# A change to a kernel

A Trainium2 kernel in raw Bass. Each change is traced through the code before it is run; then its result is given, and at the end why.

## The inputs

From the reference program:

~~~python
D_MODEL = 1024
BATCH = 1
SEQ = 512
DEPTH = 2
D_MIX = D_MODEL
W_CONV = D_MIX // 4
W_GLA = D_MIX // 4
W_MLA = D_MIX // 4
W_CFM = D_MIX // 4
SC_WIDTH = 3
GLA_HEADS = 4
GLA_DV = W_GLA // GLA_HEADS
GLA_DK = GLA_DV // 2
GLA_LOWRANK = 16
GLA_TAU = 16.0
GLA_CHUNK = 64
MLA_HEADS = 4
MLA_V_DIM = W_MLA // MLA_HEADS
MLA_NOPE = 64
MLA_ROPE = 32
MLA_Q_RANK = 256
MLA_KV_RANK = 128
ROPE_BASE = 10000.0
Q_BLOCK = 128
CFM_WIDTH = 31
D_FF = 2816
FFN_CONV_WIDTH = 3
DN_ALPHA = (2.0 * DEPTH) ** 0.25
DN_BETA = (8.0 * DEPTH) ** -0.25
EPS = 1e-5
SPLIT_SIZES = (
    W_CONV, W_CONV, W_CONV,
    GLA_HEADS * GLA_DK, GLA_HEADS * GLA_DK, W_GLA, W_GLA,
    GLA_LOWRANK, GLA_LOWRANK,
    MLA_Q_RANK, MLA_KV_RANK, MLA_ROPE,
    2 * W_CFM,
)
D_IN = sum(SPLIT_SIZES)
DEPTH_2 = 1
CTX_LEN = 256
GRID_W = 64
MIX_W = 2 * D_MODEL
SSD_HEADDIM = 64
SSD_W = 3 * MIX_W // 4
SSD_HEADS = SSD_W // SSD_HEADDIM
SSD_GROUPS = 4
SSD_HPG = SSD_HEADS // SSD_GROUPS
SSD_STATE = 128
def setup_inputs(seed=0):
    out = dict(first_inputs(seed))
    for name, value in second_inputs(seed + 1).items():
        if name != "x":
            out[name + "_2"] = value
    return out
def setup_inputs(seed=0):
    import zlib
    import numpy as np
    out = dict(_drawn_inputs(seed))
    spreads = {}
    factors = {'b_gla_a': 8.0,
     'g_gla_head': 6.704,
     'g_mla_q': 6.305,
     'g_mla_kv': 4.272,
     'g_cfm_ln': 5.17,
     'b_cfm_ln': 4.92,
     'g_branch': 3.417,
     'ctx_2': 7.158,
     'c_ctx_2': 8.0,
     'b_mod_2': 2.88,
     'norm1_w_2': 5.312,
     'norm2_w_2': 3.384,
     'conv_b_2': 21.996,
     'd_skip_2': 35.232,
     'ssd_norm_w_2': 6.205,
     'pool_scale_2': 2.799,
     'router_b_2': 6.975,
     'b1_2': 24.877,
     'b2_2': 64.0,
     'final_norm_w_2': 8.148}
    for name, (base, spread) in spreads.items():
        noise = np.random.default_rng([zlib.crc32(name.encode()), seed]).standard_normal(out[name].shape)
        drawn = base * np.exp(spread * noise) if base else spread * noise
        out[name] = jnp.asarray(drawn.astype(out[name].dtype))
    for name, factor in factors.items():
        out[name] = (out[name] * factor).astype(out[name].dtype)
    return out
~~~

## The kernel

This version passes the check below. Parts that the changes do not touch are left out, as marked.

~~~python
from contextlib import ExitStack
import numpy as np
import concourse.bass as bass
from concourse import mybir
P = 128
T = 512
TB = T // P
D = 1024
KD = D // P
DEPTH = 2
D_FF = 2816
KF = D_FF // P
HEADS = 4
DK = 32
DV = 64
NOPE = 64
ROPE = 32
MIX = 256
SCORE_SCALE = (NOPE + ROPE) ** -0.5
SUB = 16
NSUB = P // SUB
CFM_TAPS = 31
FFN_TAPS = 3
GLA_TAU = 16.0
GRID_W = 64
GRID_ROWS = T // GRID_W
POOL_WINDOWS = (2, 4, 8, 16)
POOL_PAD = max(POOL_WINDOWS) // 2
CTX = 256
CB = CTX // P
NB = TB + CB
GROUPS = 4
HPG = 6
SSD_HEADS = GROUPS * HPG
HEAD_W = 64
SSD_W = SSD_HEADS * HEAD_W
GW = HPG * HEAD_W
XC = SSD_W // P
SSD_TAPS = 5
DT_W = 2 * SSD_HEADS
EXPERTS = 32
TOP_K = 4
SPLITS = 6
MOE_TILES = 3 * KD
NSPLIT = 3
ACT_SLOTS = 9
ROWS_X = 2 * T
NO_LOGIT = -3e38
# ... lines 49 to 54 stand in the diff
EPS = 1e-5
EPS2 = 1e-6
RING = 8
TILE = 1024
TWO_PI = 2.0 * np.pi
WORK = 26016
ROUNDER = float(1.5 * 2 ** 23)
F32 = mybir.dt.float32
F32R = mybir.dt.float32r
I32 = mybir.dt.int32
ALU = mybir.AluOpType
ACT = mybir.ActivationFunctionType
AX = mybir.AxisListType.X
COMMON_COLS = [("ln_in_g", 8), ("ln_in_b", 8)]
LAYER_COLS = [("sc_w", 6), ("gla_b", 2), ("gla_head_g", 2), ("mla_q_g", 2), ("mla_kv_g", 1), ("cfm_w", 62),
              ("cfm_g", 2), ("cfm_b", 2), ("branch_g", 8), ("ln1_g", 8), ("ln1_b", 8),
              ("ffn_w", 3 * 2 * KF), ("ln2_g", 8), ("ln2_b", 8)]
BLOCK2_COLS = [("cond", 16), ("b_mod", 48), ("norm1_w", 8), ("norm2_w", 8), ("final_w", 8),
               ("conv_w", SSD_TAPS * (XC + 2 * GROUPS)), ("conv_b", XC + 2 * GROUPS), ("ssd_norm_w", XC), ("pool_scale", 4)]
ROWS = [("dt_bias", DT_W), ("a_log", DT_W), ("d_skip", SSD_HEADS), ("router_b", EXPERTS)]
CONST_COLS = [("ident", P), ("ones", P), ("ones_d", P), ("ones_mix", P), ("heads64", P), ("upto", P), ("after", P),
              ("inv_freq", 1), ("eps", 1), ("sin_sign", 1), ("eps2", 1), ("before", P), ("from", P), ("pool_share", len(POOL_WINDOWS) * GRID_W)]
def offsets(spec, start=0):
    out, at = {}, start
    for name, n in spec:
        out[name] = (at, n)
        at += n
    return out, at
COMMON_AT, at_ = offsets(COMMON_COLS)
LAYER_AT, LAYER_N = offsets(LAYER_COLS)
BLOCK2_AT, BLOCK2_N = offsets(BLOCK2_COLS, at_ + DEPTH * LAYER_N)
NCOLS = BLOCK2_N
ROW_AT, NROWS = offsets(ROWS)
CONST_AT, NCONST = offsets(CONST_COLS)
PROJ = ["a0", "a1", "gate0", "gate1", "misc", "ckv", "cq0", "cq1", "q", "k",
        "b0", "b1", "c0", "c1", "h0", "h1", "gg0", "gg1"]
SLOT = {n: i for i, n in enumerate(PROJ)}
GV_TILE = 10
BESIDE_AT = {0: "c0", 2: "h0", 4: "c1", 6: "h1", 8: "b0", 10: "b1", 12: "k"}
PADS_STEP = 8
DECAY_STEP = 1
class Count:
    def __init__(self, key, found, prefix=()):
        self.key, self.found, self.prefix, self.n = key, found, prefix, 0
    def note(self, *name):
        self.found[self.prefix + name] = (self.key, self.n)
    def up(self, *names):
        self.n += 1
        for name in names:
            self.note(*name)
        return 1
    def all_but(self, last):
        return max(self.n - last, 0)
    def close(self):
        self.found[("per_turn", self.key)] = (self.key, self.n)
def build(nc, io, marks, found):
    with ExitStack() as ctx:
        def sb(name, shape, dt=F32):
            return ctx.enter_context(nc.sbuf_tensor("sb_" + name, shape, dt))
        def sem(name):
            return ctx.enter_context(nc.semaphore(name))
        pe_done, act_done, dve_done = sem("pe_done"), sem("act_done"), sem("dve_done")
        moe_pe_done, moe_act_done, moe_dve_done = sem("moe_pe_done"), sem("moe_act_done"), sem("moe_dve_done")
        moe_pool_done = sem("moe_pool_done")
        pool_done = sem("pool_done")
        s_iota = sem("iota_loaded")
        s_bias = sem("expert_biases_loaded")
        s_zero = sem("token_rows_cleared")
        s_rows = sem("token_rows_stored")
        s_got = sem("block_rows_gathered")
        s_put = sem("block_outputs_added")
        s_sum = sem("expert_sums_loaded")
        s_hi = sem("weight_hi_made")
        s_lo = sem("weight_lo_made")
        s_freed = sem("weight_parts_used")
        sems = {"pe": pe_done, "act": act_done, "dve": dve_done, "pool": pool_done}
        s_in = sem("inputs_loaded")
        s_out = sem("output_stored")
        s_ctx = sem("context_loaded")
        s_x = [sem(f"x_part{i}_loaded") for i in range(4)]
        s_pos = sem("positions_and_rows_loaded")
        s_const = sem("constants_loaded")
        s_res = sem("residual_moved")
        s_used = sem("weight_tile_used")
        s_tile = [sem(f"weight_slot{r}_loaded") for r in range(RING)]
        bank_pairs = [ctx.enter_context(nc.psum_tensor(f"bank{i}", [P, 1024], F32)) for i in range(4)]
        banks = [bank_pairs[i // 2][:, i % 2 * 512:(i % 2 + 1) * 512] for i in range(8)]
        x_rows = nc.dram_tensor("x_rows", (ROWS_X, D), F32, kind="Internal").ap()
        y_rows = nc.dram_tensor("y_rows", (ROWS_X, D), F32, kind="Internal").ap()
        residual = nc.dram_tensor("residual", (P, KD * T), F32, kind="Internal").ap()
        cols = sb("cols", [P, NCOLS])
        consts = sb("consts", [P, NCONST])
        ring = sb("ring", [P, RING, TILE])
        hT = sb("hT", [P, KD, T])
        x_at = -(-nc.sbuf_base // 32) * 32
        xT = sb("xT", [P, KD, T])
        sq = sb("sq", [P, KD, T])
        rows_sb = sb("rows", [P, NROWS])
# ... lines 153 to 158 stand in the diff
        padc_at = -(-nc.sbuf_base // 32) * 32
        padc = sb("padc", [P, 2, T + CFM_TAPS - 1])
        pads_at = -(-nc.sbuf_base // 32) * 32
        pads = sb("pads", [P, 2, T + 2])
        work_at = -(-nc.sbuf_base // 32) * 32
        work = sb("work", [P, WORK])
        def const(name):
            a, n = CONST_AT[name]
            return consts[:, a:a + n]
        def col(l, name, i=0):
            a = COMMON_AT[name][0] if l is None else at_ + l * LAYER_N + LAYER_AT[name][0]
            return cols[:, a + i:a + i + 1]
        def col2(name, i=0, n=1):
            a = BLOCK2_AT[name][0] + i
            return cols[:, a:a + n]
        def row(name):
            a, n = ROW_AT[name]
            return rows_sb[:, a:a + n]
        place = [0]
        def region(n):
            place[0] += n
            assert place[0] <= WORK, place
            return work[:, place[0] - n:place[0]]
        def rows(n, t=T):
            return region(n * t).rearrange("p (c t) -> p c t", t=t)
        def parts(name, n, t):
            region(n * t)
            return nc.alloc_sbuf_tensor_at(name, [P, n, t], F32R, offset=work_at + 4 * (place[0] - n * t))
        proj = rows(len(PROJ))
        vtok = rows(TB, MIX)
        mixer_start = place[0]
        kc = rows(HEADS)
        qc = rows(HEADS)
        vmla = rows(TB, MIX)
        score = rows(2)
        probs = rows(2)
        pos_i = probs[:, 0, :].bitcast(I32)
        probs_t = region(2 * TB * T).rearrange("p (r s t) -> p r s t", s=TB, t=T)
        negmax, rsum = region(16), region(16)
        turned_at = place[0]
        turned = rows(2)
        place[0] = turned_at
        qdiag = region(2 * HEADS * T).rearrange("p (d j n) -> p d j n", d=2, j=TB)
# ... lines 202 to 243 left out
        yoffs = [a[:, i, 0:GW] for a in (turn_tables, rstd) for i in range(2)]
        rs_tok = sb("rs_tok", [P, TB])
        probe = sb("probe", [P, 1])
# ... lines 247 to 254 left out
        sumsq = sb("sumsq", [P, TB])
# ... lines 256 to 319 left out
        def when(*name):
            return marks[name][1] if marks is not None else 1
# ... lines 322 to 335 left out
        def _(sp):
            sp.dma_start(consts[:], io["consts"]).then_inc(s_const, 16)
            for i in range(4):
                sp.dma_start(xT[:, 2 * i:2 * i + 2, :],
                             io["x"].rearrange("p (k t) -> p k t", t=T)[:, 2 * i:2 * i + 2, :]).then_inc(s_x[i], 16)
            sp.dma_start(cols[:], io["cols"]).then_inc(s_in, 16)
            sp.dma_start(pos_i[64:128, :], io["positions"].to_broadcast([64, T])).then_inc(s_pos, 16)
            sp.dma_start(rows_sb[:], io["rows"].to_broadcast([P, NROWS])).then_inc(s_pos, 16)
            n_tiles = io["wstream"].shape[0]
            for n in range(n_tiles):
                if n >= RING:
                    sp.wait_ge(s_used, n + 1 - RING)
                sp.dma_start(ring[:, n % RING, :], io["wstream"][tile_at(n)]).then_inc(s_tile[n % RING], 16)
                if n == RING + 1:
                    sp.wait_ge(dve_done, when("zeros"))
                    zeros = padc[:].rearrange("p a t -> p (a t)")[:, 0:D]
                    sp.dma_start(x_rows[T:, :].rearrange("(g p) d -> p g d", p=P),
                                 zeros.unsqueeze(1).to_broadcast([P, ROWS_X // P - TB, D])).then_inc(s_zero, 16)
            def load(e, t, signal, count):
                if t < 2 * KD:
                    src = io["w1"][bass.ds(e * KD + t % KD, 1)].rearrange("a p n -> p (a n)")
                    src = src[:, t // KD * TILE:(t // KD + 1) * TILE]
                else:
                    src = io["w2"][bass.ds(e * KD + t - 2 * KD, 1)].rearrange("a p n -> p (a n)")
                sp.wait_ge(signal, count)
                sp.dma_start(ring[:, t % RING, :], src).then_inc(s_tile[t % RING], 16)
            for t in range(RING):
                load(0, t, s_used, n_tiles + t + 1 - RING)
            for b in range(TB):
                sp.wait_ge(act_done, when("h2_row", b, 1))
            sp.dma_start(x_rows[0:T, :].rearrange("(b p) d -> p b d", p=P), h2[:]).then_inc(s_rows, 16)
            for t in range(RING, MOE_TILES):
                load(0, t, s_lo, t + 1 - RING)
            sp.wait_ge(dve_done, when("table"))
            last = blocks_but_last(sp)
            with sp.Fori(0, last) as i:
                e = sp.value_load(table[0:1, 0, bass.ds(i + 1, 1)], min_val=0, max_val=EXPERTS - 1)
                for t in range(MOE_TILES):
                    load(e, t, s_lo, i * MOE_TILES + (MOE_TILES + t + 1 - RING))
            sp.wait_ge(s_put, last * 16 + 16)
            for b in range(TB):
                sp.dma_start(h2[:, b, :], y_rows[b * P:(b + 1) * P, :]).then_inc(s_sum, 16)
            sp.wait_ge(dve_done, when("normed", ("final",), KD - 1))
            sp.dma_start(io["out"].rearrange("p (k t) -> p k t", t=T), xT[:]).then_inc(s_out, 16)
# ... lines 380 to 397 stand in the diff
            pool.wait_ge(pe_done, when("full", "yt", MIXED_ORDER[-1]))
            pool.dma_start(iota, io["iota"]).then_inc(s_iota, 16)
            for half in range(2):
                for at, name, n in ((0, "b1", 2 * D), (2 * D, "b2", D)):
                    pool.dma_start(biases_raw[half * 32:half * 32 + 32, at:at + n], io[name]).then_inc(s_bias, 16)
            nc.gpsimd.iota(slot_row, pattern=[[P, TB]], base=T, channel_multiplier=1,
                           allow_small_or_imprecise_dtypes=True).then_inc(pool_done, did.up())
            nc.gpsimd.iota(token_row, pattern=[[P, TB]], base=-T, channel_multiplier=1,
                           allow_small_or_imprecise_dtypes=True).then_inc(pool_done, did.up(("token_row",)))
            pool.wait_ge(pool_done, did.n)
            for i in range(P // EXPERTS):
                r = slice(i * EXPERTS, (i + 1) * EXPERTS)
                nc.gpsimd.tensor_copy(idents[r, :], const("ident")[r, r]).then_inc(pool_done, did.up(("idents",)))
            pool.wait_ge(pool_done, did.n)
            pool.wait_ge(pe_done, when("full", "out2", KD - 1))
            nc.gpsimd.tensor_copy(sel, idents[:, 0:1].to_broadcast([P, P])).then_inc(pool_done,
                did.up(("first_sel",)))
            def gather():
                nc.gpsimd.indirect_dma_start(out=block_rows, out_offset=None, in_=x_rows[:, :],
                    in_offset=bass.IndirectOffsetOnAxis(ap=idx_next, axis=0)).then_inc(s_got, 16)
            pool.wait_ge(dve_done, when("table"))
            def after(turn_did, n, *waits):
                for signal, count in waits:
                    pool.wait_ge(signal, count)
                nc.gpsimd.tensor_tensor(passed[:, n:n + 1], slot_row[:, 0:1], slot_row[:, 0:1], ALU.add).then_inc(
                    moe_pool_done, turn_did.up())
            def pick_slots(turn_did, mark, j, e):
                nc.gpsimd.tensor_copy(slots, iota[:, bass.ds(j * P, P)]).then_inc(mark, turn_did.up())
                nc.gpsimd.tensor_copy(rank_e.unsqueeze(2), rank[:, :, bass.ds(e, 1)]).then_inc(mark, turn_did.up())
                nc.gpsimd.tensor_copy(picks_e[:], picks[:, :, bass.ds(e, 1), :].bitcast(F32).rearrange(
                    "p b e c -> p b (e c)")).then_inc(mark, turn_did.up())
            def block_of(i, ahead):
                e = pool.value_load(table[0:1, 0, bass.ds(i + ahead, 1)], min_val=0, max_val=EXPERTS - 1)
                return e, pool.value_load(table[0:1, 1, bass.ds(i + ahead, 1)], min_val=0, max_val=TB - 1)
            e, j = block_of(0, 1)
            pool.wait_ge(dve_done, when("picks_e"))
            pick_slots(did, pool_done, j, e)
            pool.wait_ge(pool_done, did.n)
            for b in range(TB):
                nc.gpsimd.tensor_scalar(pick[:, b, :], slots, rank_e[:, b:b + 1], None,
                    ALU.is_equal).then_inc(pool_done, did.up(("second_pick",)))
            pool.wait_ge(act_done, when("first_meta_kept"))
            nc.gpsimd.tensor_tensor(row_next, meta[:, 0:1], slot_row[:, 0:1], ALU.add).then_inc(pool_done, did.up())
            nc.gpsimd.tensor_tensor(gate_next, meta[:, 1:2], meta[:, 2:3], ALU.add).then_inc(pool_done, did.up())
            pool.wait_ge(pool_done, did.n)
            nc.gpsimd.tensor_copy(idx_next, row_next).then_inc(pool_done, did.up(("first_route",)))
            pool.wait_ge(pool_done, did.n)
# ... lines 445 to 447 left out
            def route(i, more):
                turn_did = Count("pool", found, ("moe" if more else "moe_last",))
# ... lines 450 to 452 left out
                if more:
# ... lines 454 to 471 left out
                    nc.gpsimd.tensor_copy(sel, idents[:, bass.ds(e, 1)].to_broadcast([P, P])).then_inc(
# ... lines 473 to 483 left out
        def _(pe):
            did = Count("pe", found)
            state = {"kept": None, "job": 0, "tile": 0, "pending": 0, "stream": 0, "mod": 0}
            holder = [None] * 8
            def bank(*name):
# ... lines 489 to 495 left out
                found[("bank",) + name] = ("bank", b)
# ... lines 497 to 504 left out
            def loaded(index):
                n = state["tile"]
                state["tile"] += 1
                found[("tile", n)] = ("tile", index)
# ... lines 509 to 515 left out
            def modulation(c):
# ... lines 517 to 522 left out
                for at, slot, n in ((0, first, whole), (whole, 0, 4 - whole)):
                    if n == 0:
                        continue
                    for k in range(KD):
                        j = k % 4
                        mm(out[32 * j:32 * j + 2, at * P:(at + n) * P].rearrange("p (i m) -> p i m", m=P),
                           csil[:, 2 * k:2 * k + 2], ring[:, slot:slot + n, k * P:(k + 1) * P], k < 4, k >= 4,
# ... lines 530 to 590 left out
            for l in range(DEPTH):
                in_layer = state["stream"]
                project(l, "ckv", ready=("norm_out", ("in",) if l == 0 else ("ln2", l - 1)))
# ... lines 594 to 627 left out
                def keep_bank(b, *name):
# ... lines 629 to 632 left out
                    found[("bank",) + name] = ("bank", b)
# ... lines 634 to 715 left out
                for m in range(KD):
# ... lines 717 to 722 left out
                    if m > 0:
                        running("mean", ("ln1", l), xT, m - 1, ("norm_in", ("ln1", l)))
                running("mean", ("ln1", l), xT, KD - 1, ("norm_in", ("ln1", l)))
                norm(("ln1", l), xT, 0, KD, ones_d)
                first = state["stream"]
                def split_tile(t):
                    kind, a, b = FFN_SEQ[t]
                    found[("split", l, t)] = ("tile", state["tile"])
# ... lines 731 to 758 left out
                def up(t, c, v):
                    hi, lo = split_tile(t)
                    pe.wait_ge(dve_done, when("w_lo", l, t))
                    out = bank("up", l, c, v)
                    for k in range(KD):
                        three(out, hi, lo, h_hi, h_lo, k, k, k == 0, k == KD - 1,
                              *(("up", l, c, v) if k == KD - 1 else ()))
                    did.note("split_used", l, t)
                    used()
# ... lines 768 to 780 left out
                for t, (kind, a, b) in enumerate(FFN_SEQ):
# ... lines 782 to 789 left out
                    if kind == "down":
                        if a == FFN_PARTS - 1 and b > 0:
                            running("mean", ("ln2", l), xT, b - 1, ("norm_in", ("ln2", l)))
                        if l == DEPTH - 1 and (a, b) == (FFN_PARTS - 1, CTX_VAR):
                            norm(("ctx1",), None, 0, KD, ones_d, center=False, width=CTX)
                state["stream"] = first + 2 * KF + 3 * KD
                running("mean", ("ln2", l), xT, KD - 1, ("norm_in", ("ln2", l)))
                if l == DEPTH - 1:
                    state["job"] += 1
                norm(("ln2", l), xT, 0, KD, ones_d)
            assert state["mod"] == MOD_CHUNKS
            for k in range(KD):
                running("var", ("x1",), sq, k, ("square", ("x1",)))
# ... lines 803 to 811 left out
            columns(("dt_of", "x"), w, lambda k: xT[:, k, :], 64, T, ("norm_out", ("x1",)))
# ... lines 813 to 900 left out
            def bank_in(b, *name):
# ... lines 902 to 904 left out
                found[("bank",) + name] = ("bank", b)
# ... lines 906 to 942 left out
            for half in range(2):
                outs = [bank_in(4 * half + j, "out2", 4 * half + j) for j in range(4)]
                for i, k in enumerate(MIXED_ORDER):
                    if i % 8 == 0:
                        assert state["tile"] % 4 == 0
                        found[("out2_tiles", half, i // 8)] = ("tile", state["tile"])
# ... lines 949 to 976 left out
            pe.wait_ge(pool_done, when("idents"))
# ... lines 978 to 1035 left out
            pe.wait_ge(pool_done, when("second_pick"))
            def expert_block(i, more):
                turn_did = Count("pe", found, ("moe" if more else "moe_last",))
# ... lines 1039 to 1073 left out
                for k in range(3):
                    product(2 * KD + k, act_hi, act_lo, banks[4:6], k)
                if more:
                    pe.wait_ge(moe_act_done, in_turn(i, "meta_kept", more=more))
                act_turned(1)
                if more:
                    pe.wait_ge(s_got, i * 16 + 16)
                    x_turned(0).then_inc(moe_pe_done, turn_did.up(("x_t", 0)))
                product(2 * KD + 3, act_hi, act_lo, banks[4:6], 3)
                if more:
                    x_turned(1).then_inc(moe_pe_done, turn_did.up(("x_t", 1)))
                pe.wait_ge(moe_dve_done, in_turn(i, "act_lo", 1, more=more))
                for k in range(4, KD):
                    product(2 * KD + k, act_hi, act_lo, banks[4:6], k)
                if more:
                    turn_did.close()
            last = blocks_but_last(pe)
            with pe.Fori(0, last) as i:
                expert_block(i, True)
            expert_block(last, False)
            pe.wait_ge(dve_done, when("last_rows"))
            state["job"] = 0
            for m in range(KD):
                out = bank("sums", m)
                if m % 4 == 0:
                    pe.wait_ge(moe_act_done, in_turn(last, "y_kept", m // 4, more=False))
                mm(out[:], y_slot[:, m * P:(m + 1) * P], last_rows, True, False)
                if m == 0:
                    pe.wait_ge(s_sum, 16 * TB)
                for b in range(TB):
                    mm(out[:, b * P:(b + 1) * P], h2[:, b, m * P:(m + 1) * P], ident, False, b == TB - 1,
                       *(("sums", m) if b == TB - 1 else ()))
                if m >= 2:
                    running("var", ("final",), sq, m - 2, ("square", ("final",)))
            for k in (KD - 2, KD - 1):
                running("var", ("final",), sq, k, ("square", ("final",)))
        @block.scalar
        def _(act):
            did = Count("act", found)
            norms = []
            def deviation(tag, eps="eps", width=T, scale=1.0, out=None):
                if out is None:
# ... lines 1116 to 1121 stand in the diff
                act.wait_ge(act_done, did.n)
                nc.scalar.activation(out, bank_of("var", tag)[:, 0:width], ACT.Sqrt, bias=const(eps),
                    scale=scale).then_inc(act_done, did.up(("free", "var", tag), ("deviation", tag)))
            def layer_norm(tag, src, n):
                act.wait_ge(act_done, did.n)
                for k in range(n):
                    act.wait_ge(dve_done, when("centred", tag, k))
                    nc.scalar.activation(sq[:, k, :], src[:, k, :], ACT.Square).then_inc(act_done, did.up(("square",
                        tag, k)))
                deviation(tag)
            def shifted(tag, src, dst, n, bcol, func=ACT.Identity):
                act.wait_ge(act_done, did.n)
                for k in range(n):
                    act.wait_ge(dve_done, when("normed", tag, k))
                    nc.scalar.activation(dst[:, k, :], src[:, k, :], func, bias=bcol(k)).then_inc(act_done,
                        did.up(("norm_out", tag, k)))
            act.wait_ge(s_const, 16)
            act.wait_ge(s_in, 16)
            nc.scalar.activation(csil[:], col2("cond", 0, 16), ACT.Silu).then_inc(act_done, did.up(("csil",)))
            layer_norm(("in",), xT, KD)
            shifted(("in",), xT, hT, KD, lambda k: col(None, "ln_in_b", k))
            act.wait_ge(dve_done, when("angles"))
            act.wait_ge(act_done, did.n)
            nc.scalar.activation(sin_t[64:128, :], sin_t[64:128, :], ACT.Sin).then_inc(act_done, did.up())
            act.wait_ge(act_done, did.n)
            nc.scalar.activation(cos_t[64:128, :], cos_t[64:128, :], ACT.Sin).then_inc(act_done, did.up(("sines",)))
            for l in range(DEPTH):
                def keep(name, func=ACT.Copy, **kw):
                    act.wait_ge(pe_done, when("full", "proj", l, name))
                    act.wait_ge(act_done, did.n)
                    nc.scalar.activation(proj[:, SLOT[name], :], bank_of("proj", l, name)[:], func,
                        **kw).then_inc(act_done, did.up(("free", "proj", l, name), ("proj", l, name)))
                for i, name in enumerate(("ckv", "cq0", "cq1")):
                    tag, k = (("kv", l), 0) if i == 0 else (("q", l), i - 1)
                    act.wait_ge(pe_done, when("full", "proj", l, name))
                    act.wait_ge(act_done, did.n)
                    nc.scalar.activation(sq[:, i, :], bank_of("proj", l, name)[:], ACT.Square).then_inc(act_done,
                        did.up(("square", tag, k)))
                    keep(name)
                keep("misc")
                keep("a0")
                deviation(("kv", l), scale=1.0 / P)
                deviation(("q", l))
# ... lines 1165 to 1225 left out
                for j in range(TB):
# ... lines 1227 to 1244 left out
                    if j == TB - 1:
                        for i, tag in enumerate((("cfm", l), ("branch", l, 0), ("branch", l, 2))):
                            deviation(tag, out=deviations[:, i, :])
# ... lines 1248 to 1281 left out
                for c in range(2):
                    deviation(("gla", l, c))
                deviation(("branch", l, 3))
                act.wait_ge(dve_done, when("yb_gated", l))
                squared(("branch", l, 1), y[:, 2:4, :], sq[:, 2:4, :])
                deviation(("branch", l, 1))
                layer_norm(("ln1", l), xT, KD)
                def round_tile_ff(t):
                    n = when("split", l, t)
                    act.wait_ge(s_tile[n % RING], 16 * (n // RING + 1))
                    act.wait_ge(pe_done, when("split_used", l, t - NSPLIT) if t >= NSPLIT else when("full", "var", ("ln1", l)))
# ... lines 1293 to 1296 left out
                for k in range(KD):
                    act.wait_ge(dve_done, when("normed", ("ln1", l), k))
                    nc.scalar.activation(h_hi[:, k, :], xT[:, k, :], ACT.Identity, bias=col(l, "ln1_b", k)).then_inc(
                        act_done, did.up(("h_hi", l, k)))
                shifted(("ln1", l), xT, hT, KD, lambda k: col(l, "ln1_b", k))
# ... lines 1302 to 1319 left out
                for t, (kind, c, v) in enumerate(FFN_SEQ):
# ... lines 1321 to 1324 left out
                    if l == DEPTH - 1 and (kind, c) == ("down", FFN_PARTS - 1):
# ... lines 1326 to 1331 left out
                        if v == CTX_VAR + 1:
                            deviation(("ctx1",), "eps2", CTX)
# ... lines 1334 to 1349 left out
                layer_norm(("ln2", l), xT, KD)
                if l < DEPTH - 1:
                    shifted(("ln2", l), xT, hT, KD, lambda k: col(l, "ln2_b", k))
            for k in range(KD):
                act.wait_ge(dve_done, when("normed", ("ln2", DEPTH - 1), k))
                nc.scalar.activation(hT[:, k, :], xT[:, k, :], ACT.Identity, bias=col(DEPTH - 1, "ln2_b", k)).then_inc(
                    act_done, did.up(("norm_out", ("ln2", DEPTH - 1), k)))
                if k < KD // 2:
                    act.wait_ge(act_done, did.n)
                    nc.scalar.activation(sq[:, k, :], hT[:, k, :], ACT.Square).then_inc(act_done,
                        did.up(("square", ("x1",), k)))
            deviation(("x1",), "eps2")
            shifted(("x1",), xT, xT, KD, lambda k: modv[:, k, 0:1])
# ... lines 1363 to 1521 left out
            deviation(("x2",), "eps2")
# ... lines 1523 to 1552 left out
            act.wait_ge(pool_done, when("first_route"))
            def expert_block(i, more):
                turn_did = Count("act", found, ("moe" if more else "moe_last",))
# ... lines 1556 to 1577 left out
                    round_tile(i, t)
                sigmoid(1)
                for t in range(2 * KD + SPLITS - 1, MOE_TILES):
                    round_tile(i, t)
                round_act(1)
                if more:
                    for half in range(2):
                        act.wait_ge(moe_pe_done, in_turn(i, "x_t", half, more=more))
                        nc.scalar.activation(xg_hi[:, 4 * half:4 * half + 4, :], by_slot((6, 0)[half]),
                            ACT.Copy).then_inc(moe_act_done, turn_did.up(("xg_hi", half)))
                    for t in range(MOE_TILES, MOE_TILES + SPLITS):
                        round_tile(i, t)
                act.wait_ge(s_freed, i * MOE_TILES + MOE_TILES)
                act.wait_ge(moe_pool_done, in_turn(i, "gate_cur", more=more))
                act.wait_ge(s_put, i * 16 + 16)
                for n in range(2):
                    nc.scalar.activation(y_slot[:, n * 512:(n + 1) * 512], banks[4 + n], ACT.Copy,
                        scale=gate_cur).then_inc(moe_act_done, turn_did.up(("y_kept", n)))
                if more:
                    turn_did.close()
            last = blocks_but_last(act)
            with act.Fori(0, last) as i:
                expert_block(i, True)
            expert_block(last, False)
            for k in range(KD):
                act.wait_ge(dve_done, when("summed", k))
                nc.scalar.activation(sq[:, k, :], hT[:, k, :], ACT.Square).then_inc(act_done, did.up(("square",
                    ("final",), k)))
            deviation(("final",), "eps2")
        @block.vector
        def _(dve):
            did = Count("dve", found)
            norms = []
            def modulated(c):
                out = modv[:, 4 * c:4 * c + 4, :]
                dve.wait_ge(pe_done, when("full", "mod", c))
                nc.vector.tensor_reduce(out, bank_of("mod", c)[:].rearrange("p (i j r) -> p i r j", j=4, r=32)[:, :,
                    0:2, :], AX, ALU.add).then_inc(dve_done, did.up(("free", "mod", c)))
                dve.wait_ge(dve_done, did.n)
                nc.vector.tensor_tensor(out, out, col2("b_mod", 4 * c, 4).unsqueeze(2).to_broadcast([P, 4, 2]),
                    ALU.add).then_inc(dve_done, did.up())
            def inverse(tag, width=T, out=None):
                if out is None:
# ... lines 1621 to 1627 stand in the diff
                dve.wait_ge(pe_done, when("full", "mean", tag))
                mean = bank_of("mean", tag)
                dve.wait_ge(dve_done, did.n)
                for k in range(n):
                    nc.vector.tensor_tensor(src[:, k, :], src[:, k, :], mean[:], ALU.subtract).then_inc(dve_done,
                        did.up(("centred", tag, k), *([("free", "mean", tag)] if k == n - 1 else [])))
            def scaled(tag, dst, src, n, gcol, at=None):
                inv = inverse(tag, out=at)
                for k in range(n):
                    nc.vector.scalar_tensor_tensor(out=dst[:, k, :], in0=src[:, k, :], scalar=gcol(k), in1=inv,
                        op0=ALU.mult, op1=ALU.mult).then_inc(dve_done, did.up(("normed", tag, k), *([("normed_all",
                        tag)] if k == n - 1 else [])))
            def rms_scaled(tag, dst, src, gain, width=T):
                inv = inverse(tag, width)
                for k in range(KD):
                    nc.vector.scalar_tensor_tensor(out=dst[:, k, :], in0=src[:, k, :], scalar=gain(k), in1=inv,
                        op0=ALU.mult, op1=ALU.mult).then_inc(dve_done, did.up(("normed", tag, k), *([("normed_all",
                        tag)] if k == KD - 1 else [])))
            def conv(dst, padded, taps, w):
                n = len(dst)
                for j in taps:
                    for c in range(n):
                        a, b = padded(c)[:, j:j + T], w(c, j)
                        if j == 0:
                            dve.wait_ge(dve_done, did.n)
                            nc.vector.tensor_scalar(dst[c], a, b, None, ALU.mult).then_inc(dve_done, did.up())
                        else:
                            dve.wait_ge(dve_done, did.all_but(n - 1))
                            nc.vector.scalar_tensor_tensor(out=dst[c], in0=a, scalar=b, in1=dst[c], op0=ALU.mult,
                                op1=ALU.add).then_inc(dve_done, did.up())
            nc.vector.memset(padc[:], 0.0).then_inc(dve_done, did.up(("zeros",)))
            nc.vector.memset(pads[:], 0.0).then_inc(dve_done, did.up())
            dve.wait_ge(s_const, 16)
            dve.wait_ge(s_in, 16)
            q, swapped, both = slice(64, 96), slice(96, 128), slice(64, 128)
            ang, turns = score[both, 0, :], score[both, 1, :]
            centre(("in",), xT, KD)
            scaled(("in",), xT, xT, KD, lambda k: col(None, "ln_in_g", k))
            dve.wait_ge(s_pos, 32)
            nc.vector.tensor_copy(ang, pos_i[both, :]).then_inc(dve_done, did.up())
            dve.wait_ge(dve_done, did.n)
            dve.wait_ge(dve_done, did.n)
            nc.vector.tensor_scalar(ang, ang, const("inv_freq")[both, :], None, ALU.mult).then_inc(dve_done, did.up())
# ... lines 1671 to 1702 left out
            for l in range(DEPTH):
# ... lines 1704 to 1749 left out
                def decay(piece):
# ... lines 1751 to 1765 left out
                    if piece == 4:
                        nc.vector.tensor_tensor_scan(cpos[:, 0, :], one.to_broadcast([P, T]), z_la[:, 0, :], 0.0,
                            ALU.mult, ALU.add).then_inc(dve_done, did.up())
                    if piece == 5:
                        nc.vector.tensor_tensor_scan(cpos[:, 1, 1:T], one.to_broadcast([P, T - 1]),
                            z_la[:, 1, 0:T - 1], 0.0, ALU.mult, ALU.add).then_inc(dve_done, did.up())
                    if piece in (6, 7):
# ... lines 1773 to 1776 left out
                        anchor = pos[:, :, (0, SUB - 1)[d]:(1, SUB)[d]].to_broadcast([P, T // SUB, SUB])
                        nc.vector.tensor_tensor(z_la[:, d, :].rearrange("p (n s) -> p n s", s=SUB), pos, anchor,
                            ALU.subtract).then_inc(dve_done, did.up(("qdiag_arg", l, d)))
                    if 9 <= piece < 13:
                        h = piece - 9
                        dve.wait_ge(pool_done, when("qdiag_zero", l))
# ... lines 1783 to 1789 left out
                for i in range(HEADS * TB):
# ... lines 1791 to 1808 left out
                    nc.vector.reciprocal(rsum[:, i:i + 1], rsum[:, i:i + 1]).then_inc(dve_done, did.up())
# ... lines 1810 to 1819 left out
                def key_args(j):
                    for d in range(2):
# ... lines 1822 to 1828 left out
                        nc.vector.tensor_tensor(kdec[:, d], pos.unsqueeze(1).to_broadcast([P, NSUB, P]),
                            anchor.to_broadcast([P, NSUB, P]), ALU.subtract).then_inc(dve_done,
                            did.up(("kdec_arg", l, j, d)))
                key_args(0)
                for j in range(TB):
                    kj = proj[:, SLOT["k"], j * P:(j + 1) * P]
                    for d in range(2):
                        dve.wait_ge(act_done, when("kdec_exp", l, j, d))
                        dve.wait_ge(dve_done, did.n)
                        nc.vector.scalar_tensor_tensor(out=kdec[:, d], in0=kdec[:, d], scalar=BOUND,
                            in1=kj.unsqueeze(1).to_broadcast([P, NSUB, P]), op0=ALU.min,
# ... lines 1840 to 1864 left out
                    for d, mask in enumerate((const("upto"), const("after"))):
                        dve.wait_ge(pe_done, when("full", "gdiag", l, j, d))
                        src = bank_of("gdiag", l, j, d)[:].rearrange("p (i h t) -> p h i t", h=HEADS, t=SUB)
                        m = mask.rearrange("p (i t) -> p i t", t=SUB).unsqueeze(1).to_broadcast([P, HEADS, NSUB, SUB])
# ... lines 1869 to 1888 left out
                for c in range(2):
                    o = proj[:, SLOT["b0"] + c, :]
                    dve.wait_ge(dve_done, did.n)
                    nc.vector.scalar_tensor_tensor(out=o, in0=o, scalar=col(l, "gla_head_g", c), in1=inverse(("gla",
# ... lines 1893 to 1900 left out
                for m in range(KD):
                    dve.wait_ge(pe_done, when("full", "mix", l, m))
                    dve.wait_ge(dve_done, did.n)
                    nc.vector.scalar_tensor_tensor(out=xT[:, m, :], in0=hT[:, m, :], scalar=ALPHA, in1=bank_of("mix",
                        l, m)[:], op0=ALU.mult, op1=ALU.add).then_inc(dve_done, did.up(("free", "mix", l, m),
                        ("norm_in", ("ln1", l), m)))
                dve.wait_ge(dve_done, did.n)
                centre(("ln1", l), xT, KD)
                scaled(("ln1", l), xT, xT, KD, lambda k: col(l, "ln1_g", k))
# ... lines 1910 to 1953 left out
                for t, (kind, a, b) in enumerate(FFN_SEQ):
# ... lines 1955 to 1958 left out
                    if l == DEPTH - 1 and (kind, a, b) == ("down", FFN_PARTS - 1, CTX_VAR + 2):
# ... lines 1960 to 1979 left out
                    names = [("free", "down", l, a, b)] + ([("norm_in", ("ln2", l), b)] if a == FFN_PARTS - 1 else [])
                    if a == 0:
                        dve.wait_ge(act_done, when("norm_out", ("ln1", l), b))
# ... lines 1983 to 1989 left out
                centre(("ln2", l), xT, KD)
                scaled(("ln2", l), xT, xT, KD, lambda k: col(l, "ln2_g", k))
            for k in range(KD // 2, KD):
                dve.wait_ge(act_done, when("norm_out", ("ln2", DEPTH - 1), k))
                nc.vector.tensor_tensor(sq[:, k, :], hT[:, k, :], hT[:, k, :], ALU.mult).then_inc(dve_done,
                    did.up(("square", ("x1",), k)))
            rms_scaled(("x1",), xT, hT, lambda k: gains[:, 1, k:k + 1])
            flat = lambda a: a.rearrange("p b n -> p (b n)")
            spread = lambda name: row(name).unsqueeze(1).to_broadcast([P, NB, DT_W])
# ... lines 1999 to 2046 left out
            def per_head(a, b, d, n=SSD_HEADS, at=0):
                return a[:, b, d * SSD_HEADS + at:d * SSD_HEADS + at + n].unsqueeze(2).to_broadcast([P, n, HEAD_W])
            dve.wait_ge(act_done, when("tokens", "c", XC + GROUPS - 1))
            for s, (d, kind, b) in enumerate(SCAN):
# ... lines 2051 to 2053 left out
                if s == 2 * CB:
                    dve.wait_ge(pe_done, when("full", "st", s - 1, GROUPS - 1))
                    for t in range(TB):
                        dve.wait_ge(dve_done, did.n)
                        nc.vector.tensor_tensor(by_head(ytok[:, t, :]), by_head(xtok[:, t, :]),
                            row("d_skip").unsqueeze(2).to_broadcast([P, SSD_HEADS, HEAD_W]),
# ... lines 2060 to 2066 left out
                else:
                    mask = const(("upto", "from")[d])
                    def seg_arg(g):
# ... lines 2070 to 2073 left out
                        nc.vector.tensor_tensor(seg_in[:, g % 2, :].rearrange("p (h t) -> p h t", t=P), la[:, blk,
                            a:a + HPG].unsqueeze(2).to_broadcast([P, HPG, P]), mask.unsqueeze(1).to_broadcast([P,
                            HPG, P]), ALU.mult).then_inc(dve_done, did.up(("seg_in", s, g)))
                    def decayed(g):
# ... lines 2078 to 2080 left out
                        nc.vector.tensor_tensor(v, v, cbm[:, g * P:(g + 1) * P].unsqueeze(1).to_broadcast([P, HPG,
# ... lines 2082 to 2102 left out
                    nc.vector.tensor_tensor(cbm.rearrange("p (g t) -> p g t", t=P), bank_of("cb",
                        s)[:].rearrange("p (g t) -> p g t", t=P), mask.unsqueeze(1).to_broadcast([P, GROUPS, P]),
# ... lines 2105 to 2153 left out
            def pool_window(g):
# ... lines 2155 to 2169 left out
                share = const("pool_share")[:, g * GRID_W:(g + 1) * GRID_W].unsqueeze(1).to_broadcast([P, GRID_ROWS, GRID_W])
# ... lines 2171 to 2206 left out
            for b in range(TB):
                rest_of_mixed(b)
                rest_of_out2(b)
                if b == 0:
                    dve.wait_ge(act_done, when("tok_dev"))
                    nc.vector.reciprocal(rs_tok[:], rs_tok[:]).then_inc(dve_done, did.up())
# ... lines 2213 to 2243 left out
            nc.vector.tensor_tensor(logits[:, :, 0:EXPERTS], bank_of("logits")[:,
                0:TB * EXPERTS].rearrange("p (b e) -> p b e", e=EXPERTS),
                row("router_b").unsqueeze(1).to_broadcast([P, TB, EXPERTS]), ALU.add).then_inc(dve_done,
# ... lines 2247 to 2267 left out
            nc.vector.reciprocal(gate_sum, gate_sum).then_inc(dve_done, did.up())
            dve.wait_ge(dve_done, did.n)
            nc.vector.tensor_tensor(gate, gate, gate_sum.unsqueeze(2).to_broadcast([P, TB, EXPERTS]),
# ... lines 2271 to 2294 left out
            dve.wait_ge(pool_done, when("token_row"))
            nc.vector.tensor_tensor_scan(blk_end, one.to_broadcast([P, EXPERTS]), n_blk, float(T), ALU.mult,
# ... lines 2297 to 2312 left out
            nc.vector.tensor_scalar(table_f[r, 2, :], blk_end[r, EXPERTS - 1:EXPERTS].to_broadcast([1,
                MAX_BLOCKS + 1]), -1.0 - T, None, ALU.add).then_inc(dve_done, did.up())
            nc.vector.memset(table_f[r, 3, :], 0.0).then_inc(dve_done, did.up())
            dve.wait_ge(pool_done, when("token_row"))
            dve.wait_ge(dve_done, did.n)
            nc.vector.scalar_tensor_tensor(out=picks[:, :, :, 0], in0=rank, scalar=-1.0,
                in1=token_row.unsqueeze(2).to_broadcast([P, TB, EXPERTS]), op0=ALU.mult, op1=ALU.add).then_inc(dve_done,
# ... lines 2320 to 2354 left out
            def expert_block(i, more):
                turn_did = Count("dve", found, ("moe" if more else "moe_last",))
# ... lines 2357 to 2415 left out
MOD_AT = DEPTH * (len(PROJ) + 4 + KD + 2 * KF + -(-KF // 8) * KD)
# ... lines 2417 to 2426 left out
for _l in range(DEPTH):
    MOD_AT_SPOT["var", ("ln1", _l)] = _l * (len(MOD_BEHIND) + 1)
# ... lines 2429 to 2432 left out
assert DEPTH * (len(MOD_BEHIND) + 1) == MOD_CHUNKS
# ... lines 2434 to 2485 left out
    up = np.zeros((P, 512), w.dtype)
# ... lines 2487 to 2518 left out
def layout(inputs):
    inp = {k: np.asarray(v) for k, v in inputs.items()}
    cols = [_cols(inp["ln_in_g"]), _cols(inp["ln_in_b"])]
    for l in range(DEPTH):
# ... lines 2523 to 2531 left out
    tiles = sum((layer_tiles(inp, l) for l in range(DEPTH)), []) + block2_tiles(inp)
# ... lines 2533 to 2541 left out
def kernel(**inputs):
# ... lines 2543 to 2545 left out
    def program(marks):
# ... lines 2547 to 2550 left out
        found = {}
        build(nc, io, marks, found)
        return nc, found
# ... lines 2554 to 2557 left out
~~~

## The check

Each version is built for the chip and then run in the instruction-level simulator with its race detector on. The run must end, and the outputs must be finite and agree with the reference within bounds. A version can fail by a data race, a semaphore race, a deadlock, NaN or inf, wrong values, a read of memory that it has not written, or a refusal by the build. The simulator fills memory that was never written with NaN and refuses most reads of bytes that still belong to an earlier tile.

## Change 1, to the kernel above

~~~diff
--- before.py
+++ after.py
@@ -49,6 +49,8 @@
 PICKED = 3e38
 SWIGLU_ALPHA = 1.702
 SWIGLU_LIMIT = 7.0
+OWN_COLUMNS = 320
+SHARED_NORMS = ("in", "ln1", "ln2", "x1")
 SIGMOID_LIMIT = float(1.0 / (1.0 + np.exp(-SWIGLU_ALPHA * SWIGLU_LIMIT)))
 MAX_BLOCKS = T * TOP_K // P + EXPERTS
 ALPHA = (2.0 * DEPTH) ** 0.25
@@ -153,6 +155,7 @@
         csil = sb("csil", [P, 16])
         modv = sb("modv", [P, 48, 2])
         gains = sb("gains", [P, 3, KD])
+        minus_one = sb("minus_one", [P, 1])
         rstd = sb("rstd", [P, 2, T])
         turn_tables = sb("turn_tables", [P, 2, T])
         cos_t, sin_t = turn_tables[:, 0, :], turn_tables[:, 1, :]
@@ -380,18 +383,31 @@
             sp.wait_ge(s_out, 16)
         @block.gpsimd
         def _(pool):
+            def inverse(tag):
+                pool.wait_ge(act_done, when("deviation", tag))
+                rest = rstd[:, when("deviation_slot", tag), OWN_COLUMNS:T]
+                nc.gpsimd.tensor_tensor(rest, rest, minus_one[:, 0:1].to_broadcast([P, T - OWN_COLUMNS]),
+                    ALU.pow).then_inc(pool_done, did.up(("inverse", tag)))
+            did = Count("pool", found)
+            nc.gpsimd.memset(minus_one[:], -1.0).then_inc(pool_done, did.up())
+            pool.wait_ge(pool_done, did.n)
+            inverse(("in",))
             pool.wait_ge(pe_done, when("full", "proj", 0, "cq1"))
             pool.dma_start(y_rows.rearrange("(g p) d -> p g d", p=P),
                            padc[:].rearrange("p a t -> p (a t)")[:, 0:D].unsqueeze(1).to_broadcast(
                                [P, ROWS_X // P, D])).then_inc(s_put, 16)
-            did = Count("pool", found)
             for l in range(DEPTH):
                 pool.wait_ge(dve_done, when("query", l, HEADS - 1))
                 nc.gpsimd.memset(qdiag, 0.0).then_inc(pool_done, did.up(("qdiag_zero", l)))
+                inverse(("ln1", l))
+                if l < DEPTH - 1:
+                    inverse(("ln2", l))
             pool.wait_ge(pe_done, when("full", "up", DEPTH - 1, KF - 1, 1))
             pool.dma_start(hc, io["ctx"].rearrange("p (k t) -> p k t", t=CTX)).then_inc(s_ctx, 16)
+            inverse(("ln2", DEPTH - 1))
             pool.wait_ge(act_done, when("norm_out", ("ln2", DEPTH - 1), KD - 1))
             pool.dma_start(residual.rearrange("p (k t) -> p k t", t=T), hT[:]).then_inc(s_res, 16)
+            inverse(("x1",))
             pool.wait_ge(s_res, 16)
             pool.wait_ge(dve_done, when("gated", Z_BESIDE - 1))
             pool.dma_start(hT[:], residual.rearrange("p (k t) -> p k t", t=T)).then_inc(s_res, 16)
@@ -1116,6 +1132,7 @@
                     if len(norms) >= 2:
                         act.wait_ge(dve_done, when("normed_all", norms[-2]))
                     out = rstd[:, len(norms) % 2, 0:width]
+                    found[("deviation_slot", tag)] = ("slot", len(norms) % 2)
                     norms.append(tag)
                 nc.scalar.activation(probe[0:1, :], const("ones")[0:1, 0:1], ACT.Sqrt).then_inc(act_done, did.up())
                 act.wait_ge(pe_done, when("full", "var", tag))
@@ -1621,7 +1638,11 @@
                     out = rstd[:, len(norms) % 2, 0:width]
                     norms.append(tag)
                 dve.wait_ge(act_done, when("deviation", tag))
-                nc.vector.reciprocal(out, out).then_inc(dve_done, did.up())
+                if tag[0] in SHARED_NORMS:
+                    nc.vector.reciprocal(out[:, 0:OWN_COLUMNS], out[:, 0:OWN_COLUMNS]).then_inc(dve_done, did.up())
+                    dve.wait_ge(pool_done, when("inverse", tag))
+                else:
+                    nc.vector.reciprocal(out, out).then_inc(dve_done, did.up())
                 dve.wait_ge(dve_done, did.n)
                 return out
             def centre(tag, src, n):
~~~

### Trace

1. The hunks, in order.
- Constants: `OWN_COLUMNS = 320` and `SHARED_NORMS`, four tag names.
- SBUF: `minus_one` [P, 1] fp32, placed between `gains` and `rstd`.
- GpSimd: a helper `inverse(tag)` works on `rstd[:, slot, 320:512]` with `ALU.pow`. `did` is created earlier. A memset of `minus_one` is added, and calls for "in", "ln1", "ln2" and "x1". The semaphores are `act_done` and `pool_done`.
- ScalarE: `deviation` records `("deviation_slot", tag)`.
- VectorE: `inverse` takes columns 0:320 for shared tags and waits for Pool; other tags keep the whole reciprocal.

2. Constants. `SHARED_NORMS` is compared with `tag[0]`. The tags `("in",)`, `("ln1", l)`, `("ln2", l)` and `("x1",)` match. "kv", "q", "gla", "cfm", "branch", "ctx1", "x2" and "final" do not, so those keep the full reciprocal. With DEPTH = 2 the shared set has 1 + 2 + 2 + 1 = 6 norms.
Pool's calls are "in", then ln1 0, ln2 0, ln1 1, ln2 1, x1: also six, so every VectorE wait has a mark.

3. Space for `minus_one`. The tensor is 4 bytes, 32 if padded. The printed tensors in bytes: cols 742 × 4 = 2968, consts 1412 × 4 = 5648, ring 32768, hT/xT/sq 49152, rows 608, csil/modv/gains 544, rstd and turn_tables 8192, padc 4336, pads 4112, work 104064. These add to 212392. Rounding cols, consts, padc and pads up to 32 adds 56, giving 212448, and `minus_one` makes 212480. `rs_tok`, `probe` and `sumsq` make 212576 at 32 each.
The Trainium skill's SBUF page puts usable space at about 208 KiB, 212992 bytes. A few hundred remain, less whatever lines 247 to 254 may allocate. Those lines are left out; the printed ones fit. `padc_at`, `pads_at` and `work_at` are computed after the insertion from `nc.sbuf_base`, so the aliases move with it; `x_at` lies before it.

4. Can the Pool operand be refused? The op reads two SBUF operands and writes SBUF: `rest` is [128, 192], starting at byte 1280 of a slot, and `minus_one` is broadcast to [128, 192]. All fp32, no PSUM, same partitions. The Trainium skill does not say whether `pow` is among GpSimd's elementwise ops. Nothing printed makes it illegal, and GpSimd's elementwise path computes in fp32 in software. The base is sqrt(var + eps) > 0, so exponent -1 gives the finite reciprocal. A residual doubt remains here.

5. Who writes `minus_one` before its first read? `nc.gpsimd.memset(minus_one[:], -1.0)` takes `pool_done` to 1, then `pool.wait_ge(pool_done, did.n)` waits for 1. All eight cores have written before any pow reads. No other code writes it.

6. Does Pool use the right slot? `when("deviation_slot", tag)` returns `marks[name][1]`, and in the first build, without marks, 1. ScalarE stores `("slot", len(norms) % 2)` before the append, the index used in `out`. The first norm, "in", gets slot 0, and the second program reads 0. The first build's placeholder only shapes an instruction. This has the same form as the stored `("bank", b)` and `("tile", index)` entries. VectorE keeps its own `norms`; its full reciprocal on that slot had to agree with ScalarE already, because its result is multiplied in. Calls with `out` given skip the entry, and no shared tag passes `out` in the printed calls.

7. Are the columns ordered? ScalarE writes 0:512 with the increment that marks `("deviation", tag)`. Both VectorE and Pool wait for that mark. VectorE then writes 0:320 while Pool writes 320:512, which are disjoint. VectorE next waits for `("inverse", tag)` and for its own `did.n`, so both halves have landed before `scalar_tensor_tensor` reads 512 columns. Could ScalarE rewrite the slot too early? Two norms later it waits for `normed_all` of `norms[-2]`, whose instruction ran after VectorE's wait on Pool. That closes reuse. The later alias `yoffs` on `rstd` follows x1 by the same chain.

8. Semaphore counts on Pool: memset 1, "in" 2, qdiag 0 is 3, ln1 0 is 4, ln2 0 is 5, qdiag 1 is 6, ln1 1 is 7, ln2 1 is 8, x1 is 9. Can two increments be in flight together, so that a wait is met by the wrong one? After count 3, VectorE's `pool_done` wait for `qdiag_zero` precedes the work leading to ln1's deviation, so inverse ln1 starts after count 3 has landed. From 4 to 5, ln2's deviation needs ln1's normed output, which needs count 4. From 5 to 6, the memset waits for `query` of layer 1, which is after ln2 0. From 8 to 9, x1 needs ln2 1. The later iotas wait for `yt`, which is after x1. Each increment is ordered before the next. Moving `did` up keeps one counter, so later marks shift consistently.

9. Deadlock over Pool's order. "in" comes before the wait for `cq1`; that projection itself needs the "in" norm, so the y_rows DMA is not delayed beyond its old wait. In layer 0, inverse ln1 blocks Pool only after `qdiag_zero`; no other Pool work is due before ln2 0, and layer 1's query follows ln2 0. In layer 1, inverse ln1 precedes the wait for the last `up`, which lies after ln1, so the `hc` DMA is still issued when `up` completes. ctx1 and the last downs can therefore proceed, and inverse ln2 1 comes after that DMA. `norm_out` of ln2 needs this inverse, and the residual store follows it.
The x1 inverse precedes `pool.wait_ge(s_res, 16)`. Deviation x1 needs squares of hT and sums from PE. The printed path asks for no later Pool action, and the reload of hT waits for `gated` anyway. No cycle appears.

10. Could concurrent VectorE and Pool work be harmful? The reciprocal and the pow may contend for the shared port; the Trainium skill's SBUF page describes an exclusive lock, where the loser blocks. That costs time and not values.

11. Weighing. No certain fault was met. The riskiest new access is Pool's write of `rstd[:, slot, 320:512]`, closed by `dve.wait_ge(pool_done, when("inverse", tag))` before the multiply and by the `normed_all` wait before reuse. Remaining doubt lies in acceptance of `pow` on GpSimd and in the unseen allocations. The forecast is a pass.

Verdict before the run: it passes the check (chance of passing: 85 in 100).

### Result

The version passed the check.

## Why change 1 passed

A near version was refused by the build:

~~~text
AssertionError: tensor_scalar on nc.gpsimd: op0=add and op1=pow must each be one of bypass, add, subtract, mult, max, min, is_equal, is_gt, is_ge, is_le, is_lt, the Pool engine's TENSOR_SCALAR op set (neuron-cc: NCC_IXCG966 "Instruction engine check failed (Pool)"; a bit-vector op pair is a Vector-engine-only form there, NCC_IBIR766). not_equal and the bit-vector ops run on nc.vector.tensor_scalar; divide, pow, mod and abs_max on neither engine's tensor_scalar
  line 2570, in program: build(nc, io, marks, found)
  line 383, in build: @block.gpsimd
  line 391, in _: inverse(("in",))
  line 388, in inverse: nc.gpsimd.tensor_scalar(rest, rest, 0.0, -1.0, ALU.add,
~~~

From that version to this one:

~~~diff
--- before.py
+++ after.py
@@ -156,4 +156,5 @@
         modv = sb("modv", [P, 48, 2])
         gains = sb("gains", [P, 3, KD])
+        minus_one = sb("minus_one", [P, 1])
         rstd = sb("rstd", [P, 2, T])
         turn_tables = sb("turn_tables", [P, 2, T])
@@ -386,7 +387,9 @@
                 pool.wait_ge(act_done, when("deviation", tag))
                 rest = rstd[:, when("deviation_slot", tag), OWN_COLUMNS:T]
-                nc.gpsimd.tensor_scalar(rest, rest, 0.0, -1.0, ALU.add,
+                nc.gpsimd.tensor_tensor(rest, rest, minus_one[:, 0:1].to_broadcast([P, T - OWN_COLUMNS]),
                     ALU.pow).then_inc(pool_done, did.up(("inverse", tag)))
             did = Count("pool", found)
+            nc.gpsimd.memset(minus_one[:], -1.0).then_inc(pool_done, did.up())
+            pool.wait_ge(pool_done, did.n)
             inverse(("in",))
             pool.wait_ge(pe_done, when("full", "proj", 0, "cq1"))
~~~

The place most likely to break was the new Pool instruction. The near version wrote `nc.gpsimd.tensor_scalar(rest, rest, 0.0, -1.0, ALU.add,` with `ALU.pow` as second op. The build refused it at `inverse(("in",))`: add is in the Pool engine's TENSOR_SCALAR set, pow is not. That rule comes from the message; no skill page lists the set.

The passing line makes pow the op of `nc.gpsimd.tensor_tensor`, with the exponent read from `minus_one[:, 0:1].to_broadcast([P, T - OWN_COLUMNS])`. The build accepted this form; how it behaves on a chip is not run. The immediate thereby became memory, which needs a writer: `nc.gpsimd.memset(minus_one[:], -1.0)`, followed by `pool.wait_ge(pool_done, did.n)` before the first pow. Removing that wait is not run.

The split itself holds by the code. VectorE takes columns 0:320 and Pool 320:512, each after its own wait on `act_done` for `when("deviation", tag)`. `dve.wait_ge(pool_done, when("inverse", tag))` stands before the multiply, and ScalarE waits for `normed_all` of `norms[-2]` before it rewrites a slot.

The trace in hindsight. Step 4 decided it: it found that no printed line or page forbids pow on GpSimd and kept the doubt open. Steps 5 to 9 close the real risks: the memset and wait for `minus_one`, slot 0 for "in", the disjoint 320 and 192 columns, and nine ordered Pool increments up to x1. The recounted space is 212576 bytes against about 208 KiB, leaving a few hundred. Step 3 leaned on left-out allocations and step 4 on an unstated op set. The result settles that the build takes pow in this tensor_tensor form and that the space suffices; it settles nothing about the chip.

To carry over. When elementwise work moves to the Pool engine, check the op against the set of that exact instruction form: here pow was refused in tensor_scalar and accepted in tensor_tensor. If an immediate becomes a tensor operand, check its writer and the wait before its first read.
